# A change to a kernel

A Trainium2 kernel in raw Bass. Each change is traced through the code before it is run; then its result is given, and at the end why.

## The inputs

From the reference program:

~~~python
D_MODEL = 1024
BATCH = 1
SEQ = 256
DEPTH = 2
DEC_BATCH = 1
DEC_SEQ = 1024
PAST_LEN = 128
HEAD_DIM = 64
D_MIX = D_MODEL
D_DIL = 3 * D_MIX // 8
D_NA = D_MIX // 4
D_CONV = D_MIX - D_DIL - D_NA
N_DIL_HEADS = D_DIL // HEAD_DIM
N_NA_HEADS = D_NA // HEAD_DIM
D_IN = 3 * D_MIX
CONV_WIDTH = 3
DIL_BRANCHES = ((128, 1), (512, 4), (2048, 16))
DIL_BLOCK = 128
GRID_W = 64
NA_ROWS = 8
NA_COLS = 16
NA_COL_BLOCK = 16
NA_KEY_COLS = 32
ROPE_THETA = 10000.0
D_FF = -(-8 * D_MODEL // (3 * 256)) * 256
RMS_EPS = 1e-6
kernel_name = 'hybrid_bidir_conv_dilated_natten_encoder'
_drawn_inputs = setup_inputs
def setup_inputs(seed: int = 0) -> dict:
    key = jax.random.key(seed)
    ks = jax.random.split(key, 14)
    nrm = lambda k, shape, scale: jax.random.normal(k, shape, jnp.float32) * scale
    gain = lambda k: 1.0 + 0.05 * jax.random.normal(k, (DEPTH, D_MODEL), jnp.float32)
    return {
        'x_prompt': nrm(ks[0], (BATCH, SEQ, D_MODEL), 1.0),
        'x_sample': nrm(ks[1], (DEC_BATCH, DEC_SEQ, D_MODEL), 1.0),
        'g_pre_mix': gain(ks[2]),
        'w_in': nrm(ks[3], (DEPTH, D_MODEL, D_IN), D_MODEL ** -0.5),
        'conv_w': nrm(ks[4], (DEPTH, CONV_WIDTH, D_CONV), CONV_WIDTH ** -0.5),
        'rpb': nrm(ks[5], (DEPTH, N_NA_HEADS, 2 * NA_ROWS - 1, 2 * NA_COLS - 1), 0.2),
        'w_out': nrm(ks[6], (DEPTH, D_MIX, D_MODEL), D_MIX ** -0.5),
        'g_post_mix': gain(ks[7]),
        'g_pre_ffn': gain(ks[8]),
        'w_gate': nrm(ks[9], (DEPTH, D_MODEL, D_FF), D_MODEL ** -0.5),
        'w_up': nrm(ks[10], (DEPTH, D_MODEL, D_FF), D_MODEL ** -0.5),
        'w_down': nrm(ks[11], (DEPTH, D_FF, D_MODEL), D_FF ** -0.5),
        'g_post_ffn': gain(ks[12]),
    }
def setup_inputs(seed=0):
    import zlib
    import numpy as np
    out = dict(_drawn_inputs(seed))
    spreads = {}
    factors = {}
    for name, (base, spread) in spreads.items():
        noise = np.random.default_rng([zlib.crc32(name.encode()), seed]).standard_normal(out[name].shape)
        drawn = base * np.exp(spread * noise) if base else spread * noise
        out[name] = __import__('jax').numpy.asarray(drawn.astype(out[name].dtype))
    for name, factor in factors.items():
        out[name] = (out[name] * factor).astype(out[name].dtype)
    return out
~~~

## The kernel

This version passes the check below. Parts that the changes do not touch are left out, as marked.

~~~python
from contextlib import ExitStack
import numpy as np
import concourse.bass as bass
from concourse import mybir
F32 = mybir.dt.float32
F32R = mybir.dt.float32r
ALU = mybir.AluOpType
ACT = mybir.ActivationFunctionType
P = 128
DEPTH = 2
D = 1024
KT = D // P
S_SAMPLE, S_PROMPT = 1024, 256
T = S_SAMPLE + S_PROMPT
CHUNKS = ((0, 512), (512, 512), (1024, 256))
NCH = len(CHUNKS)
TILES = T // P
HD = 64
# ... lines 19 to 21 left out
FT = D_FF // P
GRID_W, NA_ROWS, NA_COLS = 64, 8, 16
EPS = 1e-6
SCRATCH = 256
# ... lines 26 to 33 stand in the diff
    if i < 2:
        return 0, 4
    if i >= 6:
        return 4, 4
    return i - 2, 5
NA_UNITS = [(i, h) + na_keys(i) for i in range(TILES) for h in range(2)]
NU = len(DIL_UNITS)
NP = NU // 2
BLOCKS = 5
DIL = (0, 1, 2)
# ... lines 44 to 50 stand in the diff
SUM_BANK = 7
WARM = 20
CONV_AT = (1, 513, S_SAMPLE + 2)
STAGES = FT // 2
# ... lines 55 to 60 stand in the diff
    starts = [0]
    for u in units:
        starts.append(starts[-1] + len(quads(u[3])))
    return starts
class Numbered(dict):
    def __init__(self, keys):
        super().__init__()
        for key in keys:
            assert key not in self, key
# ... lines 70 to 102 left out
for L in range(DEPTH):
# ... lines 104 to 126 left out
LOADED, BEFORE, holder, count = {}, {}, {}, {}
for unit in WEIGHTS:
    s = SLOT[unit]
    count[s] = count.get(s, 0) + 1
# ... lines 131 to 135 left out
def gate_up(L, s, c=None):
# ... lines 137 to 142 left out
def last_stage(L):
    first = first_block(L + 1) if L + 1 < DEPTH else []
# ... lines 145 to 149 left out
    for L in range(DEPTH):
# ... lines 151 to 163 left out
DN_AT = {g: n for n, g in enumerate(DN)}
# ... lines 165 to 173 left out
    for L in range(DEPTH):
# ... lines 175 to 186 left out
for L in range(DEPTH):
# ... lines 188 to 195 left out
def earlier(event):
    same = [ev for ev in EVENTS if ev[1] == event[1]]
    at = same.index(event)
# ... lines 199 to 212 left out
    for L in range(DEPTH):
# ... lines 214 to 225 left out
ON_VECTOR = [(-1, "x", 0), (-1, "x", 1)] + [(2 * L + 1, "x", 0) for L in range(DEPTH - 1)]
# ... lines 227 to 229 left out
Z_LAST = [(2 * DEPTH - 1, "x", c, k) for c in range(NCH) for k in range(KT)]
Z_HALF = Numbered(Z_STEPS + Z_LAST)
Z = Numbered(Z_STEPS + Z_LAST)
XHI = Numbered([q for q in SQUARE if q[1] == "x"])
XLO = Numbered([q for q in SQUARE if q[1] == "x"])
# ... lines 235 to 240 stand in the diff
    inv = (f(1.0) / (f(10000.0) ** (np.arange(0, HD, 2, dtype=f) / f(HD)))).astype(f)
    ang = (np.arange(S_SAMPLE, dtype=f)[None, :] * inv[:, None]).astype(f)
    cos, sin = np.cos(ang).astype(f), np.sin(ang).astype(f)
# ... lines 244 to 252 stand in the diff
    cmask = np.tile(np.where(ok, 0.0, MASKED).astype(f), (2, 1))
    eye_ones = np.concatenate([np.eye(P, dtype=f), np.ones((P, P), f)], 1)
    return np.ascontiguousarray(np.concatenate([cos128, sin128, log, cmask], 1)), eye_ones
def build(nc, xt, w_in, w_out, w_gate, w_up, w_down, gains, conv_w, rpb, tables, small, mixed,
          parked, out):
    with ExitStack() as ctx:
        at = [SCRATCH]
        def place(name, shape, dt=F32, offset=None):
            size = int(np.prod(shape[1:])) * 4
            if offset is None:
                offset, at[0] = at[0], at[0] + (size + 31) // 32 * 32
            assert offset + size <= TOP, (name, offset + size)
            return nc.alloc_sbuf_tensor_at(name, shape, dt, offset=offset)
        XH = [place(f"XH{c}", [P, KT, n], F32R) for c, (t0, n) in enumerate(CHUNKS)]
        x_at = at[0]
        XL = [place(f"XL{c}", [P, KT, n], F32R) for c, (t0, n) in enumerate(CHUNKS)]
        X = [place(f"X{c}", [P, KT, n], offset=x_at + KT * t0 * 4) for c, (t0, n) in enumerate(CHUNKS)]
        RS = place("RS", [P, T])
        w_at = at[0]
        at[0] += 5 * 8192
        EYE = place("EYE", [P, 2 * P])
        ident, ones = EYE[:, 0:P], EYE[:, P:2 * P]
# ... lines 275 to 279 left out
        base = at[0]
        slots = [w_at + 8192 * s for s in range(5)] + \
                [base + o for o in (91168, 57376, 65568, 73760, 82976)]
        WH = [place(f"WH{s}", [P, KT, P], F32R, offset=o) for s, o in enumerate(slots)]
        WL = [place(f"WL{s}", [P, KT, P], F32R, offset=o + 4096) for s, o in enumerate(slots)]
        RAW = [place(f"RAW{s}", [P, KT, P], offset=o + 4096) for s, o in enumerate(slots)]
        QH = place("QH", [P, T], F32R, offset=base)
        QL = place("QL", [P, T], F32R, offset=base + 5120)
        KH = place("KH", [P, T], F32R, offset=base + 10240)
        KL = place("KL", [P, T], F32R, offset=base + 15360)
# ... lines 290 to 311 stand in the diff
        SQ = {k: place(f"SQ{k}", [P, 2, 512], offset=base + o) for k, o in (("y", 40992), ("x", 45088))}
        SS2 = place("SS2", [P, 256], offset=base + 81952)
        SS = {k: place(f"SS{k}", [P, 512], offset=base + o) for k, o in (("y", 49184), ("x", 51232))}
        RT = [place(f"RT{i}", [P, 512], offset=base + 53280 + 2048 * i) for i in range(2)]
        HH = [place(f"HH{t}", [P, T], F32R, offset=base + 57376 + 5120 * t) for t in range(2)]
        HL = [place(f"HL{t}", [P, T], F32R, offset=base + 67616 + 5120 * t) for t in range(2)]
        HF = [place(f"HF{t}", [P, T], offset=base + 67616 + 5120 * t) for t in range(2)]
        SG = place("SG", [P, T], offset=base + 77856)
        PS = ctx.enter_context(nc.psum_tensor("PS", [P, 8, 512], F32))
        def sem(name):
            return ctx.enter_context(nc.semaphore(name))
# ... lines 323 to 331 left out
        s_tab = sem("tab")
        s_log = sem("log")
        s_bias_in = sem("bias_in")
# ... lines 335 to 347 left out
        s_stack_lo = sem("stack_lo")
        s_vt = sem("vt")
        s_vh = sem("vh")
# ... lines 351 to 356 stand in the diff
        s_ptl = sem("ptl")
        s_pv = sem("pv")
        s_recip = sem("recip")
# ... lines 360 to 362 left out
        s_yb = sem("yb")
# ... lines 364 to 379 left out
        s_add = sem("add")
# ... lines 381 to 383 left out
        s_half = sem("half")
# ... lines 385 to 406 left out
            key = (e, kind, c, k)
            return (s_addv, ADD_V[key]) if key[:3] in ON_VECTOR else (s_add, ADD[key])
        def conv_out(c):
# ... lines 410 to 415 stand in the diff
            views = {"k": w_in, "q": w_in, "v": w_in, "c": w_in, "h": w_in, "b": w_in, "o": w_out,
                     "g": w_gate, "u": w_up, "d": w_down}
            def column(kind, i):
                if kind in "kqv":
                    part = "qkv".index(kind)
                    return part * 3 + i if i in DIL else 9 + part * 2 + i - 3
# ... lines 422 to 424 left out
            def load(unit):
                L, kind, i = unit
                s = SLOT[unit]
                if BEFORE[unit] is not None:
                    sp.wait_ge(s_group, final(BEFORE[unit]))
                sp.dma_start(RAW[s][:, :, :].rearrange("p t n -> p (t n)"),
                             views[kind][L, column(kind, i), :, :]).then_inc(s_load[s], 16)
            def chunk_of(flat, c):
                t0, n = CHUNKS[c]
# ... lines 434 to 440 stand in the diff
                sp.wait_ge(s_drained, DRAIN[key])
                if SWAP[key] > 1:
                    sp.wait_ge(s_rope, SWAP[key] - 1)
                SWAP.step(key)
                for q in range(4):
                    o = q ^ 1
                    sp.dma_start(SW[32 * o:32 * o + 32, 0:n], RAW_OF[part][32 * q:32 * q + 32, span(c)]) \
                        .then_inc(s_swap, 16)
            def residual(e, c):
                L = e // 2
                sp.wait_ge(s_group, GROUP[(L, "u", FT - 1, c) if e % 2 else (L, "o", KT - 1, c)])
                if e:
                    sp.wait_ge(s_zst[c], 16 * e)
                src = chunk_of(xt if e == 0 else parked[(e - 1) % 2], c)
                sp.dma_start(X[c][:, :, :].rearrange("p t n -> p (t n)"), src).then_inc(s_res[c], 16)
            def store(e, c):
                sp.wait_ge(s_z, Z[e, "x", c, KT - 1])
# ... lines 458 to 460 left out
            def store_last(e, c):
                n = CHUNKS[c][1]
                for k in range(0, KT, 2):
                    sp.wait_ge(s_z, Z[e, "x", c, k + 1])
                    sp.dma_start(chunk_of(out, c)[:, k * n:(k + 2) * n],
                                 stream(e)[c][:, k:k + 2, :].rearrange("p t n -> p (t n)")) \
                        .then_inc(s_zst[c], 16)
            def taps(L, j):
                if L + j:
                    sp.wait_ge(s_tap, 3 * (3 * L + j))
                sp.dma_start(CW, conv_w[L, j, :, :]).then_inc(s_cw, 16)
# ... lines 472 to 478 stand in the diff
                    rows = slice(1, 15) if half == 0 else slice(0, 14)
                    for h in range(2):
                        sp.dma_start(EB[64 * half:64 * half + 64, h, :, :], rpb[L, 2 * j + h, :, rows, :]) \
                            .then_inc(s_bias_in, 16)
            load((0, "k", 0))
            sp.dma_start(G[:, :], gains).then_inc(s_gains, 16)
            for i in range(4):
                sp.dma_start(ACC[0][:, 2 * i:2 * i + 2, :].rearrange("p t n -> p (t n)"),
# ... lines 487 to 492 left out
            sp.dma_start(EYE[:, :], small).then_inc(s_small, 16)
# ... lines 494 to 496 left out
            for L in range(DEPTH):
# ... lines 498 to 537 left out
                sp.wait_ge(s_stack_lo, STACK_LO[L, "q", 4, 2])
                load((L, "o", 4))
                sp.wait_ge(s_yout, 16 * 4 * (L + 1))
                sp.wait_ge(s_cout, 32 * 2 * (L + 1))
                for c, (t0, n) in enumerate(CHUNKS):
                    sp.wait_ge(s_drained, DRAIN[L, "b", 2, c])
# ... lines 544 to 550 left out
                sp.wait_ge(s_masked, NU * (BLOCKS * L + 5))
                load((L, "o", 7))
                sp.wait_ge(s_pv, NP * (BLOCKS * L + 5))
                load((L, "g", 0))
                sp.wait_ge(s_yb, 2 * TILES * (BLOCKS * L + 5))
# ... lines 556 to 576 left out
                if L + 1 < DEPTH:
# ... lines 578 to 582 left out
                    sp.wait_ge(s_h, HID[L, FT - 1, 2])
# ... lines 584 to 593 left out
            for c in range(NCH):
                sp.wait_ge(s_zst[c], 16 * (2 * DEPTH + (KT // 2 - 1 if c == 2 else 0)))
        @block.gpsimd
        def _(pool):
            def low(unit):
# ... lines 599 to 602 left out
            def add(e, kind, c, k):
# ... lines 604 to 626 left out
            def scale_taps(L, j):
                pool.wait_ge(s_tap, 3 * (3 * L + j + 1))
                for c in range(NCH):
                    own = TA[:, CONV_AT[c] - 1:CONV_AT[c] - 1 + CHUNKS[c][1]]
                    nc.gpsimd.tensor_tensor(own, own, RS[:, span(c)], ALU.mult) \
                        .then_inc(s_scaled_y, SCALED_Y.step((L, j, c)))
            def mixed_low(L, c, m):
                b0, b1 = MIXED_PIECES[m]
                pool.wait_ge(s_mhi, MIXED[L, c, m])
                src = YB[:, span(c)] if b0 == LAST else conv_out(c) if b1 == KT else X[c][:, b0:b1, :]
# ... lines 637 to 639 left out
                nc.gpsimd.tensor_tensor(dst, src, high_part.bitcast(F32), ALU.subtract).then_inc(s_mlo, 1)
# ... lines 641 to 755 left out
        def _(act):
            def high(unit):
# ... lines 758 to 761 left out
            def square(src, e, kind, c, k):
# ... lines 763 to 774 left out
                nc.scalar.activation(dst, src, ACT.Square).then_inc(s_sq, SQUARE.step((e, kind, c, k)))
# ... lines 776 to 798 left out
            def split(L, part, b, c):
                key = (L, part, b, c)
                if b in DIL:
# ... lines 802 to 804 left out
                if part == "k" and c == 0:
                    if b:
                        act.wait_ge(s_scored, NU * (BLOCKS * L + b))
                    else:
                        act.wait_ge(s_xl, XLO[2 * L - 1, "x", 2, KT - 1])
                        for cc in range(NCH) if L else ():
                            act.wait_ge(s_zst[cc], 16 * 2 * L)
# ... lines 812 to 822 stand in the diff
                first = NU * nb
                def exp(u):
                    i, h, k0, nkt = units[u]
                    act.wait_ge(s_masked, first + u + 1)
                    nc.scalar.activation(PR[:, u % 2, 0:nkt * P], PR[:, u % 2, 0:nkt * P], ACT.Exp,
                                         scale=-1.0, bias=NM[:, u % 4:u % 4 + 1],
                                         accum_out=SM[:, u % 4:u % 4 + 1]).then_inc(s_exped, 1)
                def across(pair):
# ... lines 831 to 838 stand in the diff
                    for g, (a, n) in enumerate(quads(units[u][3])):
                        act.wait_ge(s_tp, tp + starts[u] + g + 1)
                        nc.scalar.activation(
                            PT[u % 2][:, 0, a:a + n, :].rearrange("p t q -> p (t q)"),
                            PS[:, 4 + g, 0:n * P], ACT.Copy).then_inc(s_pth, 1)
                    if u + 1 < NU:
                        exp(u + 1)
                    beside(u)
                across(NP - 1)
            def store_block(L, b):
                act.wait_ge(s_yb, 2 * TILES * (BLOCKS * L + b + 1))
                act.dma_start(mixed[b, :, :], YB[:, :]).then_inc(s_yout, 16)
# ... lines 851 to 854 left out
            def mixed_high(L, c, m):
                b0, b1 = MIXED_PIECES[m]
                if b0 == LAST:
                    act.wait_ge(s_yb, 2 * (TILES * (BLOCKS * L + LAST) + min(4 * c + 4, TILES)))
                    src, dst = YB[:, span(c)], XH[c][:, b0, :]
                elif b1 == KT:
                    act.wait_ge(s_drained, DRAIN[L, "b", 2, c])
                    src, dst = conv_out(c), XH[c][:, b0, :]
                else:
                    act.wait_ge(s_mload[c], 32 * (L + 1))
                    src, dst = X[c][:, b0:b1, :], XH[c][:, b0:b1, :]
                nc.scalar.activation(dst, src, ACT.Copy).then_inc(s_mhi, MIXED.step((L, c, m)))
            def out_drain(L, c, i):
                e, n = 2 * L, CHUNKS[c][1]
                ps = PS[:, OUT_BANK(c, i), 0:n]
                act.wait_ge(s_group, GROUP[L, "o", i, c])
                square(ps, e, "y", c, i)
                nc.scalar.activation(YO[c][:, i, :], ps, ACT.Copy).then_inc(s_yo, YO_DONE.step((L, "o", i, c)))
# ... lines 873 to 1087 left out
        def _(dve):
            def add_square(e, kind, c, k):
# ... lines 1090 to 1093 left out
                nc.vector.tensor_tensor(SS[kind][:, 0:n], SS[kind][:, 0:n], SQ[kind][:, k % 2, 0:n],
                                        ALU.add).then_inc(s_addv, ADD_V.step((e, kind, c, k)))
            def step(e, c, k):
# ... lines 1097 to 1102 left out
                if k < KT:
# ... lines 1104 to 1107 left out
                    nc.vector.tensor_tensor(z, z, X[c][:, k, :], ALU.add).then_inc(s_z, Z.step(key))
# ... lines 1109 to 1121 left out
            def drain(L, part, i, c):
# ... lines 1123 to 1136 left out
                ps = PS[:, bank_of(*key), 0:CHUNKS[c][1]]
# ... lines 1138 to 1146 left out
                else:
                    own = TA[:, CONV_AT[c] - 1:CONV_AT[c] - 1 + CHUNKS[c][1]]
                    ins = nc.vector.tensor_tensor(conv_out(c), ps, own, ALU.mult)
                ins.then_inc(s_drained, DRAIN.step(key))
            def rope(L, part, b, c):
                key = (L, part, b, c)
                n = CHUNKS[c][1]
                raw = RAW_OF[part][:, span(c)]
# ... lines 1155 to 1163 left out
                nc.vector.tensor_tensor(raw, raw, SW[:, 0:n], ALU.add).then_inc(s_rope, ROPE.step(key))
            def low(L, part, b, c):
# ... lines 1166 to 1168 left out
                nc.vector.tensor_tensor(dst[:, span(c)], RAW_OF[part][:, span(c)],
                                        high_part[:, span(c)].bitcast(F32), ALU.subtract) \
                    .then_inc(s_stack_lo, STACK_LO.step(key))
            def tap(L, j, n):
                if n == 0:
                    dve.wait_ge(s_cw, 16 * (3 * L + j + 1))
                    dve.wait_ge(s_drained, DRAIN[L, "h", j, 2])
                    nc.vector.tensor_scalar(TA[:, 0:T + 1], TC[:, 1:T + 2], CW[:, 1:2], None, ALU.mult) \
                        .then_inc(s_tap, 1)
                    return
                at = (None, 0, 2)[n]
# ... lines 1180 to 1190 stand in the diff
                units, starts, tp = units_of(b), quad_starts(units_of(b)), TP_BASE[nb]
                first = NU * nb
                def mask(u):
                    i, h, k0, nkt = units[u]
                    if u == 0 and b not in DIL:
                        dve.wait_ge(s_biased, 5 * (2 * L + b - 2))
                    dve.wait_ge(s_scored, first + u + 1)
# ... lines 1198 to 1206 stand in the diff
                    nc.vector.tensor_tensor(YS[0:HD, :, :], ps[:, :, 1, :], YS[0:HD, :, :], ALU.add) \
                        .then_inc(s_summed, 1)
                    dve.wait_ge(s_summed, 2 * (NP * nb + pair) + 1)
                    nc.vector.tensor_tensor(YS[0:HD, :, :], ps[:, :, 0, :], YS[0:HD, :, :], ALU.add) \
                        .then_inc(s_summed, 1)
                def y(pair):
                    i = units[2 * pair][0]
                    if pair == 0 and b:
                        dve.wait_ge(s_yout, 16 * (4 * L + b))
                    dve.wait_ge(s_summed, 2 * (NP * nb + pair + 1))
# ... lines 1217 to 1227 stand in the diff
                    for g, (a, n) in enumerate(quads(units[u][3])):
                        dve.wait_ge(s_pth, tp + starts[u] + g + 1)
                        high = PT[u % 2][:, 0, a:a + n, :].rearrange("p t q -> p (t q)")
                        nc.vector.tensor_tensor(
                            PT[u % 2][:, 1, a:a + n, :].rearrange("p t q -> p (t q)"),
                            PS[:, 4 + g, 0:n * P], high.bitcast(F32), ALU.subtract) \
# ... lines 1234 to 1238 left out
                    if u % 2:
                        a = u % 4 - 1
                        dve.wait_ge(s_exped, first + u + 1)
                        nc.vector.reciprocal(RC[:, :, :], SM[:, a:a + 2].unsqueeze(2).to_broadcast([P, 2, HD])) \
                            .then_inc(s_recip, 1)
                    beside(u)
# ... lines 1245 to 1252 stand in the diff
                t = i if i < 8 else i - 8
                e = 6 + 2 * (na_keys(i)[0] % 8 - t)
                return EB[:, h, e:e + 2 * nkt, :].rearrange("p r k -> p (r k)")
            def masked_biases(L, j):
                dve.wait_ge(s_bias_in, 16 * (9 * L + 4 * (j + 1) + 1))
                e3 = EB[:, :, :, :].rearrange("p h r k -> p (h r) k")
                nc.vector.tensor_tensor(e3, e3, CMASK[:, :].unsqueeze(1).to_broadcast([P, 28, GRID_W]),
                                        ALU.add).then_inc(s_biased, 1)
            def inner_biases(L, j):
# ... lines 1262 to 1265 left out
                nc.vector.memset(IB[0:64, :, 8:10, :], MASKED).then_inc(s_biased, 1)
                nc.vector.memset(IB[64:128, :, 0:1, :], MASKED).then_inc(s_biased, 1)
                nc.vector.memset(IB[64:128, :, 9:10, :], MASKED).then_inc(s_biased, 1)
# ... lines 1269 to 1281 left out
            def accumulate(L, s, c, k):
# ... lines 1283 to 1286 left out
                ps = PS[:, bank_of(*key), 0:CHUNKS[c][1]]
# ... lines 1288 to 1304 left out
            for L in range(DEPTH):
                for c in range(NCH):
                    for part in "qv" if L and c == 0 else "kqv":
                        drain(L, part, 0, c)
                    if c < 2:
                        rope(L, "k", 0, c)
                        if c:
                            low(L, "k", 0, 0)
                            low(L, "q", 0, 0)
                        rope(L, "q", 0, c)
                low(L, "k", 0, 1)
                low(L, "q", 0, 1)
                for b in range(BLOCKS):
                    nb = BLOCKS * L + b
                    steps = fill_steps(L, b)
                    cover = cover_groups(L, b)
                    if b == LAST:
# ... lines 1322 to 1328 stand in the diff
                        if L:
                            dve.wait_ge(s_zst[2], 16 * 2 * L)
                        for col in (0, S_SAMPLE + 1, T + 2):
                            nc.vector.memset(TC[:, col:col + 1], 0.0).then_inc(s_edge, 1)
                        dve.wait_ge(s_log, 16 * (L + 1))
# ... lines 1334 to 1443 left out
        def _(pe):
# ... lines 1445 to 1448 left out
            def tiles(key, ts, order=tuple(range(KT))):
                c, s = key[3], SLOT[key[:3]]
                out = PS[:, bank_of(*key), 0:CHUNKS[c][1]]
                for t in ts:
                    k = order[t]
                    last = products(out, WH[s][:, k, :], WL[s][:, k, :], XH[c][:, k, :], XL[c][:, k, :],
                                    t == 0, t == KT - 1)
                if t == KT - 1:
                    last.then_inc(s_group, GROUP.step(key))
# ... lines 1458 to 1464 left out
            def sum_squares(e, kind, c):
# ... lines 1466 to 1468 left out
                for j in range(CHUNKS[c][1] // P):
                    last = nc.tensor.matmul(PS[:, SUM_BANK, j:j + 1], sums(e, kind, c)[:, j * P:(j + 1) * P],
                                            ones[:, 0:1], start=True, stop=True)
                last.then_inc(s_sumd, SUMMED.step((e, kind, c)))
            def spread(e, kind, c):
                pe.wait_ge(s_inverted, INVERTED[e, kind, c])
                for j in range(CHUNKS[c][1] // P):
                    last = nc.tensor.transpose(PS[:, SUM_BANK, j * P:(j + 1) * P],
                                               RI[:, j:j + 1].to_broadcast([P, P]), ident)
                last.then_inc(s_spread, SPREAD.step((e, kind, c)))
# ... lines 1479 to 1501 left out
            def cover(L, b, c, ts=range(KT)):
                key = (L,) + COVER[b] + (c,)
                if ts[0] == 0:
# ... lines 1505 to 1507 left out
                            pe.wait_ge(s_rstd, RSTD[2 * L - 1, "x", 2])
                        else:
                            drained((L, "vq"[c], 0, 1))
# ... lines 1511 to 1522 stand in the diff
                units, starts, tp = units_of(b), quad_starts(units_of(b)), TP_BASE[nb]
                first = NU * nb
                def scores(pair):
                    i, _, k0, nkt = units[2 * pair]
                    if pair:
# ... lines 1528 to 1533 stand in the diff
                            for h in range(2):
                                own = slice(HD * h, HD * h + HD)
                                last = nc.tensor.matmul(PS[:, 2 * h + a // 4, 0:n * P],
# ... lines 1537 to 1542 stand in the diff
                    pe.wait_ge(s_exped, first + u + 1)
                    if u:
                        pe.wait_ge(s_ptl, tp + starts[u])
                    else:
                        drained((L,) + COVER[b] + (1,))
                    for g, (a, n) in enumerate(quads(nkt)):
                        for j in range(n):
                            last = nc.tensor.transpose(
                                PS[:, 4 + g, j * P:(j + 1) * P],
                                PR[:, u % 2, (a + j) * P:(a + j + 1) * P], ident)
                        last.then_inc(s_tp, 1)
                def values(pair):
                    i, _, k0, nkt = units[2 * pair]
# ... lines 1556 to 1565 stand in the diff
                    pe.wait_ge(s_recip, NP * nb + pair + 1)
                    pe.wait_ge(s_summed, 2 * (NP * nb + pair + 1))
                    nc.tensor.transpose(PS[:, Y_BANK, 0:P], RC[:, :, :].rearrange("p h d -> p (h d)"), ident) \
                        .then_inc(s_rb, 1)
                steps, holder = fill_steps(L, b), (L,) + COVER[b] + (2,)
                def fill(u):
# ... lines 1572 to 1574 left out
                    if t0 == 0:
                        before = fill_groups(L, b).index(key)
                        drained(fill_groups(L, b)[before - 1] if before else holder)
# ... lines 1578 to 1588 stand in the diff
                    turn(u)
                    if u % 2 == 0 and u + 2 < NU:
                        scores(u // 2 + 1)
# ... lines 1592 to 1598 left out
                values(NP - 1)
# ... lines 1600 to 1604 left out
            def output_group(L, c, i, ts):
# ... lines 1606 to 1610 left out
                if i == 0:
                    pe.wait_ge(s_mlo, MIXED[L, c, len(MIXED_PIECES) - 1 if ts[-1] > 3 else 1])
# ... lines 1613 to 1627 left out
            def gate_up_group(key, event=None):
# ... lines 1629 to 1631 left out
                first = n % (2 * FT * NCH)
                if first < 4:
                    pe.wait_ge(s_yo, YO_DONE[L, "o", first + 2, 2])
# ... lines 1635 to 1639 left out
            def down_groups(L, s, c):
# ... lines 1641 to 1643 left out
                for k in range(KT):
                    key = (L, "d", s, c, k)
                    at = DN_AT[key]
                    if at % (STAGES * NCH * KT) >= 3:
                        pe.wait_ge(s_acc, ACC_DONE[DN[at - 3]])
                    for t in range(2):
                        w = SLOT[L, "d", 2 * s + t]
                        last = products(PS[:, bank_of(*key), 0:n], WH[w][:, k, :], WL[w][:, k, :],
                                        HH[t][:, t0:t0 + n], HL[t][:, t0:t0 + n], t == 0, t == 1)
                    last.then_inc(s_group, GROUP.step(key))
# ... lines 1654 to 1730 left out
def bank_of(L, kind, i, c, k=0):
# ... lines 1732 to 1740 left out
def kernel(x_prompt, x_sample, g_pre_mix, w_in, conv_w, rpb, w_out, g_post_mix,
# ... lines 1742 to 1748 left out
    def units(w):
# ... lines 1750 to 1758 left out
    tables, small = constants()
# ... lines 1760 to 1765 left out
    parked = [nc.dram_tensor(f"parked{i}", [P, KT * T], F32, kind="Internal").ap() for i in range(2)]
# ... lines 1767 to 1773 left out
~~~

## The check

Each version is built for the chip and then run in the instruction-level simulator with its race detector on. The run must end, and the outputs must be finite and agree with the reference within bounds. A version can fail by a data race, a semaphore race, a deadlock, NaN or inf, wrong values, a read of memory that it has not written, or a refusal by the build. The simulator fills memory that was never written with NaN and refuses most reads of bytes that still belong to an earlier tile.

## Change 1, to the kernel above

~~~diff
--- before.py
+++ after.py
@@ -26,8 +26,10 @@
 MASKED = -1e30
 SCALE = HD ** -0.5
 TOP = 229247
-DIL_UNITS = [(i, h, 0, 8) for i in range(8) for h in range(2)] + \
+DIL_UNITS = [(i, h, 4 * (i // 4), 6) for i in range(8) for h in range(2)] + \
             [(i, h, 8, 2) for i in (8, 9) for h in range(2)]
+STEP = 4
+HALF_S = S_SAMPLE // 2
 def na_keys(i):
     if i >= 8:
         return 8, 2
@@ -44,7 +46,8 @@
 LAST = 4
 MIXED_ORDER = (0, 1, 2, 3, 5, 6, 7, LAST)
 MIXED_PIECES = ((0, 2), (2, 4), (5, 7), (7, 8), (LAST, LAST + 1))
-VBANKS = ((0, 0, 4), (1, 4, 4), (3, 8, 2))
+V_TILES = ((0, 0, (0, 1, 2, 3)), (1, 0, (4, 5, 6, 7)), (3, 0, (8, 9)))
+V_STEPPED = ((2, 0, ((0, 1), (1, 1), (2, 1), (3, 1))), (6, 0, ((0, 0), (1, 0))), (6, 2 * P, ((2, 0), (3, 0))))
 FILL_BANK = 7
 Y_BANK = 6
 COVER_BANKS = (5, 4, FILL_BANK)
@@ -55,6 +58,14 @@
 END = STAGES - 1
 def quads(nkt):
     return [(a, min(4, nkt - a)) for a in range(0, nkt, 4)]
+def half_of(i):
+    return divmod(i, STEP)
+def v_groups(b):
+    return V_TILES + V_STEPPED if b in DIL else V_TILES
+LOG_BESIDE = (HALF_S + 3, HALF_S + 3 + P + 3)
+LOG_STEPPED = (LOG_BESIDE[1] + P + 3, LOG_BESIDE[1] + P + 3 + P)
+LOG_PROMPT = LOG_STEPPED[1] + P
+NLOG = LOG_PROMPT + 3 * P
 def units_of(b):
     return DIL_UNITS if b in DIL else NA_UNITS
 def quad_starts(units):
@@ -235,6 +246,9 @@
 TP_BASE = [0]
 for nb in range(DEPTH * BLOCKS):
     TP_BASE.append(TP_BASE[-1] + quad_starts(units_of(nb % BLOCKS))[-1])
+V_BASE = [0]
+for nb in range(DEPTH * BLOCKS):
+    V_BASE.append(V_BASE[-1] + len(v_groups(nb % BLOCKS)))
 MIXED = Numbered([(L, c, n) for L in range(DEPTH) for c in range(NCH) for n in range(len(MIXED_PIECES))])
 def constants():
     f = np.float32
@@ -244,9 +258,18 @@
     cos, sin = (np.concatenate([t, t[:, :S_PROMPT]], 1) for t in (cos, sin))
     cos128 = np.concatenate([cos] * 4, 0)
     sin128 = np.concatenate([-sin, sin, -sin, sin], 0)
-    d = np.abs(np.arange(1920)[None, :] - 896 - np.arange(P)[:, None])
-    count = (d <= 64).astype(int) + ((d % 4 == 0) & (d <= 256)) + (d % 16 == 0)
-    log = np.where(count > 0, np.log(np.maximum(count, 1)), MASKED).astype(f)
+    q = np.arange(P)[:, None]
+    def log_count(d):
+        d = np.abs(d)
+        count = (d <= 64).astype(int) + ((d % 4 == 0) & (d <= 256)) + (d % 16 == 0)
+        return np.where(count > 0, np.log(np.maximum(count, 1)), MASKED).astype(f)
+    own = np.arange(HALF_S + 3)[None, :] - 3 - STEP * q
+    beside = [np.arange(P + 3)[None, :] - 3 + first - STEP * q for first in (HALF_S, -P)]
+    stepped = [STEP * (np.arange(P)[None, :] + first - q) for first in (P, -P)]
+    prompt = np.arange(3 * P)[None, :] - P - q
+    log = np.concatenate([log_count(own)] + [np.where(d % STEP, log_count(d), f(MASKED)) for d in beside]
+                         + [log_count(d) for d in stepped] + [log_count(prompt)], 1)
+    assert log.shape[1] == NLOG
     qc = np.arange(GRID_W)
     start = np.clip(qc - NA_COLS // 2, 0, GRID_W - NA_COLS)
     ok = (qc[None, :] >= start[:, None]) & (qc[None, :] < start[:, None] + NA_COLS)
@@ -290,22 +313,24 @@
         V = place("V", [P, TILES, 2, P], F32R, offset=base + 20480)
         YB = place("YB", [P, T], offset=base + 30720)
         TC = place("TC", [P, T + 4], offset=base + 35840)
-        PR = place("PR", [P, 2, 1024], offset=base + 40992)
-        pt = (w_at + 4 * 8192, base + 49184)
-        PT = [place(f"PT{i}", [P, 2, 8, P], F32R, offset=o) for i, o in enumerate(pt)]
+        PR = place("PR", [P, 2, 6 * P], offset=base + 40992)
+        pt = (w_at + 4 * 8192, base + 51232)
+        PT = [place(f"PT{i}", [P, 2, 6, P], F32R, offset=o) for i, o in enumerate(pt)]
+        VS = [place(f"VS{i}", [P, n, 2, P], F32R, offset=o)
+              for i, (n, o) in enumerate(((4, base + 47136), (2, w_at + 4 * 8192 + 6144), (2, base + 95872)))]
         RAW_OF = {part: place("R" + part, [P, T], offset=base + 57376 + 5120 * n)
                   for n, part in enumerate("kqv")}
         TA = place("TA", [P, T + 4], offset=base + 72736)
         SW = place("SW", [P, 512], offset=base + 77888)
-        TAB = place("TAB", [P, 2 * T + 1920], offset=base + 79936)
+        TAB = place("TAB", [P, 2 * T + NLOG], offset=base + 79936)
         COS, SIN, LOG = TAB[:, 0:T], TAB[:, T:2 * T], TAB[:, 2 * T:]
         CMASK = place("CMASK", [P, GRID_W], offset=base + 82080)
         EB = place("EB", [P, 2, 14, GRID_W], offset=base + 82976)
         IB = place("IB", [P, 2, 10, GRID_W], offset=base + 90176)
-        STAT = place("STAT", [P, 16], offset=base + 97856)
-        NM, SM, CW = STAT[:, 0:4], STAT[:, 4:8], STAT[:, 12:15]
-        YS = place("YS", [P, 2, P], offset=base + 97920)
-        RC = place("RC", [P, 2, HD], offset=base + 98944)
+        STAT = place("STAT", [P, 16], offset=base + 97920)
+        NM, SM, NM_OWN, CW = STAT[:, 0:4], STAT[:, 4:8], STAT[:, 8:12], STAT[:, 12:15]
+        YS = place("YS", [P, 2, P], offset=base + 97984)
+        RC = place("RC", [P, 2, HD], offset=base + 99008)
         YO = [place(f"YO{c}", [P, KT, CHUNKS[c][1]], offset=base + o)
               for c, o in enumerate((0, 16384, 32768))]
         ACC = [place(f"ACC{c}", [P, KT, n], offset=base + KT * t0 * 4) for c, (t0, n) in enumerate(CHUNKS)]
@@ -351,6 +376,7 @@
         s_vl = sem("vl")
         s_scored = sem("scored")
         s_masked = sem("masked")
+        s_own = sem("own")
         s_exped = sem("exped")
         s_tp = sem("tp")
         s_pth = sem("pth")
@@ -410,6 +436,17 @@
             return TC[:, CONV_AT[c]:CONV_AT[c] + CHUNKS[c][1]]
         def span(c):
             return slice(CHUNKS[c][0], CHUNKS[c][0] + CHUNKS[c][1])
+        def stepped(flat, half, r):
+            return flat[:, HALF_S * half:HALF_S * half + HALF_S].rearrange("p (j r) -> p r j", r=STEP)[:, r, :]
+        def v_home(g, tiles):
+            return V[:, tiles[0]:tiles[0] + len(tiles), :, :] if g < len(V_TILES) else VS[g - len(V_TILES)][:, :, :, :]
+        def values_of(b, i, k0, a, h):
+            if b not in DIL or i >= 8 or a < 4:
+                return V[:, k0 + a, h, :]
+            half, r = half_of(i)
+            if a == 4:
+                return V[:, 4 - half, h, :]
+            return VS[0][:, r, h, :] if half == 0 else VS[1 + r // 2][:, r % 2, h, :]
         block = ctx.enter_context(nc.Block())
         @block.sync
         def _(sp):
@@ -434,7 +471,7 @@
                 return flat[:, KT * t0:KT * (t0 + n)]
             def load_tables(L):
                 sp.dma_start(TAB[:, 0:2 * T], tables[:, 0:2 * T]).then_inc(s_tab, 16)
-                sp.dma_start(LOG, tables[:, 2 * T:2 * T + 1920]).then_inc(s_log, 16)
+                sp.dma_start(LOG, tables[:, 2 * T:2 * T + NLOG]).then_inc(s_log, 16)
             def swap(L, part, b, c):
                 n = CHUNKS[c][1]
                 key = (L, part, b, c)
@@ -472,7 +509,7 @@
             def biases(L, j):
                 if j == 0:
                     sp.wait_ge(s_rope, ROPE[L, "q", 2, 2])
-                    sp.dma_start(CMASK[:, :], tables[:, 2 * T + 1920:]).then_inc(s_bias_in, 16)
+                    sp.dma_start(CMASK[:, :], tables[:, 2 * T + NLOG:]).then_inc(s_bias_in, 16)
                 else:
                     sp.wait_ge(s_masked, NU * (BLOCKS * L + 3 + j))
                 for half in range(2):
@@ -812,11 +849,11 @@
                 dst = KH if part == "k" else QH
                 nc.scalar.activation(dst[:, span(c)], RAW_OF[part][:, span(c)], ACT.Copy) \
                     .then_inc(s_stack_hi, STACK_HI.step(key))
-            def split_v(nb):
-                for g, (bank, a, n) in enumerate(VBANKS):
-                    act.wait_ge(s_vt, 3 * nb + g + 1)
-                    ps = PS[:, bank, 0:n * P].rearrange("p (t h d) -> p t h d", h=2, d=HD)
-                    nc.scalar.activation(V[:, a:a + n, :, 0:HD], ps, ACT.Copy).then_inc(s_vh, 1)
+            def split_v(nb, which):
+                for g, (bank, at, ts) in list(enumerate(v_groups(nb % BLOCKS)))[which]:
+                    act.wait_ge(s_vt, V_BASE[nb] + (g + 1 if g < 4 else len(v_groups(nb % BLOCKS))))
+                    ps = PS[:, bank, at:at + len(ts) * P].rearrange("p (t h d) -> p t h d", h=2, d=HD)
+                    nc.scalar.activation(v_home(g, ts)[:, :, :, 0:HD], ps, ACT.Copy).then_inc(s_vh, 1)
             def attention(L, b, beside):
                 nb = BLOCKS * L + b
                 units, starts, tp = units_of(b), quad_starts(units_of(b)), TP_BASE[nb]
@@ -831,8 +868,9 @@
                     act.wait_ge(s_pv, NP * nb + pair + 1)
                     ps = PS[HD:P, Y_BANK, :].rearrange("p (h m q) -> p h m q", h=2, m=2)
                     nc.scalar.activation(YS[0:HD, :, :], ps[:, :, 0, :], ACT.Copy).then_inc(s_across, 1)
-                split_v(nb)
+                split_v(nb, slice(0, 4))
                 exp(0)
+                split_v(nb, slice(4, None))
                 for u in range(NU):
                     if u and u % 2 == 0:
                         across(u // 2 - 1)
@@ -1180,11 +1218,12 @@
                 dve.wait_ge(s_tap, 3 * (3 * L + j) + n)
                 nc.vector.scalar_tensor_tensor(TA[:, 0:T + 1], TC[:, at:at + T + 1], CW[:, at:at + 1],
                                                TA[:, 0:T + 1], ALU.mult, ALU.add).then_inc(s_tap, 1)
-            def split_v(nb):
-                for g, (bank, a, n) in enumerate(VBANKS):
-                    dve.wait_ge(s_vh, 3 * nb + g + 1)
-                    ps = PS[:, bank, 0:n * P].rearrange("p (t h d) -> p t h d", h=2, d=HD)
-                    nc.vector.tensor_tensor(V[:, a:a + n, :, HD:P], ps, V[:, a:a + n, :, 0:HD].bitcast(F32),
+            def split_v(nb, which):
+                for g, (bank, at, ts) in list(enumerate(v_groups(nb % BLOCKS)))[which]:
+                    dve.wait_ge(s_vh, V_BASE[nb] + g + 1)
+                    ps = PS[:, bank, at:at + len(ts) * P].rearrange("p (t h d) -> p t h d", h=2, d=HD)
+                    home = v_home(g, ts)
+                    nc.vector.tensor_tensor(home[:, :, :, HD:P], ps, home[:, :, :, 0:HD].bitcast(F32),
                                             ALU.subtract).then_inc(s_vl, 1)
             def attention(L, b, table, beside, last_cover):
                 nb = BLOCKS * L + b
@@ -1198,9 +1237,26 @@
                     if u >= 2:
                         dve.wait_ge(s_tp, tp + starts[u - 1])
                     ps = PS[:, 2 * (u % 2):2 * (u % 2) + 2, :].rearrange("p b n -> p (b n)")
+                    if b in DIL and i < 8:
+                        mask_halves(u, ps)
+                        return
                     nc.vector.tensor_tensor_reduce(PR[:, u % 2, 0:nkt * P], ps[:, 0:nkt * P],
                                                    table(i, h, nkt), -1.0, 3e38, ALU.add, ALU.min,
                                                    NM[:, u % 4:u % 4 + 1]).then_inc(s_masked, 1)
+                def mask_halves(u, ps):
+                    i, n = units[u][0], u % 4
+                    half, r = half_of(i)
+                    low, high = LOG_BESIDE[half] + 3 - r, LOG_STEPPED[half]
+                    nc.vector.tensor_tensor_reduce(PR[:, u % 2, 0:HALF_S], ps[:, 0:HALF_S],
+                                                   LOG[:, 3 - r:3 - r + HALF_S], -1.0, 3e38, ALU.add, ALU.min,
+                                                   NM_OWN[:, n:n + 1]).then_inc(s_own, 1)
+                    dve.wait_ge(s_own, 16 * (DIL[-1] + 1) * L + 16 * b + u + 1)
+                    other = slice(HALF_S, HALF_S + 2 * P)
+                    tab = LOG[:, low:2 * high - low].rearrange("p (m n) -> p m n", m=2)[:, :, 0:P]
+                    nc.vector.tensor_tensor_reduce(PR[:, u % 2, other].rearrange("p (m n) -> p m n", m=2),
+                                                   ps[:, other].rearrange("p (m n) -> p m n", m=2),
+                                                   tab, -1.0, NM_OWN[:, n:n + 1], ALU.add, ALU.min,
+                                                   NM[:, n:n + 1]).then_inc(s_masked, 1)
                 def add_parts(pair):
                     dve.wait_ge(s_across, NP * nb + pair + 1)
                     ps = PS[0:HD, Y_BANK, :].rearrange("p (h m q) -> p h m q", h=2, m=2)
@@ -1217,11 +1273,13 @@
                     dve.wait_ge(s_rb, NP * nb + pair + 1)
                     for h in range(2):
                         own = slice(HD * h, HD * h + HD)
-                        nc.vector.tensor_tensor(YB[own, i * P:(i + 1) * P], PS[own, Y_BANK, 0:P], YS[0:HD, h, :],
+                        to = stepped(YB, *half_of(i)) if b in DIL and i < 8 else YB[:, i * P:(i + 1) * P]
+                        nc.vector.tensor_tensor(to[own, :], PS[own, Y_BANK, 0:P], YS[0:HD, h, :],
                                                 ALU.mult).then_inc(s_yb, 1)
                 mask(0)
                 mask(1)
                 drain(*last_cover)
+                split_v(nb, slice(4, None))
                 for u in range(NU):
                     if u > 1 and u % 2:
                         y(u // 2 - 1)
@@ -1245,8 +1303,8 @@
                 add_parts(NP - 1)
                 y(NP - 1)
             def dil_table(i, h, nkt):
-                t = i if i < 8 else i - 8
-                return LOG[:, 896 - P * t:896 - P * t + nkt * P]
+                at = LOG_PROMPT + P * (9 - i)
+                return LOG[:, at:at + nkt * P]
             def na_table(i, h, nkt):
                 if 2 <= i < 6:
                     return IB[:, h, :, :].rearrange("p r k -> p (r k)")
@@ -1322,7 +1380,7 @@
                         masked_biases(L, 1)
                         inner_biases(L, 1)
                     drain(*cover[0])
-                    split_v(nb)
+                    split_v(nb, slice(0, 4))
                     drain(*cover[1])
                     if b == 0:
                         dve.wait_ge(s_sq, SQUARE[2 * L - 1, "x", 2, KT - 1])
@@ -1511,12 +1569,12 @@
                     elif c == 2:
                         drained(fill_groups(L, b - 1)[-1])
                 tiles(key, ts)
-            def turn_v(nb):
-                for bank, a, n in VBANKS:
-                    for j in range(n):
-                        t = a + j
-                        last = nc.tensor.transpose(PS[:, bank, j * P:(j + 1) * P],
-                                                   RAW_OF["v"][:, t * P:(t + 1) * P], ident)
+            def turn_v(nb, which):
+                raw = RAW_OF["v"]
+                for bank, at, ts in v_groups(nb % BLOCKS)[which]:
+                    for j, t in enumerate(ts):
+                        src = raw[:, t * P:(t + 1) * P] if t in range(TILES) else stepped(raw, t[1], t[0])
+                        last = nc.tensor.transpose(PS[:, bank, at + j * P:at + (j + 1) * P], src, ident)
                     last.then_inc(s_vt, 1)
             def attention(L, b):
                 nb = BLOCKS * L + b
@@ -1528,6 +1586,9 @@
                         pe.wait_ge(s_masked, first + 2 * pair)
                     if pair in (0, 4, 8):
                         pe.wait_ge(s_stack_lo, STACK_LO[(L, "k", b, 1) if pair == 0 else (L, "q", b, pair // 4)])
+                    if b in DIL and i < 8:
+                        scores_halves(pair)
+                        return
                     for a, n in quads(nkt):
                         keys = slice((k0 + a) * P, (k0 + a + n) * P)
                         for m, (q, k) in enumerate(((QH, KH), (QH, KL), (QL, KH))):
@@ -1537,6 +1598,19 @@
                                                         q[own, i * P:(i + 1) * P], k[own, keys],
                                                         start=m == 0, stop=m == 2)
                                 if m == 2 and a + n == nkt:
+                                    last.then_inc(s_scored, 1)
+                def scores_halves(pair):
+                    half, r = half_of(units[2 * pair][0])
+                    for part, (bank, at, n) in enumerate(((0, 0, HALF_S), (1, 0, P), (1, P, P))):
+                        for m, (q, k) in enumerate(((QH, KH), (QH, KL), (QL, KH))):
+                            keys = (k[:, HALF_S * half:HALF_S * half + HALF_S],
+                                    k[:, (4 - half) * P:(5 - half) * P], stepped(k, 1 - half, r))[part]
+                            for h in range(2):
+                                own = slice(HD * h, HD * h + HD)
+                                last = nc.tensor.matmul(PS[:, 2 * h + bank, at:at + n],
+                                                        stepped(q, half, r)[own, :], keys[own, :],
+                                                        start=m == 0, stop=m == 2)
+                                if m == 2 and part == 2:
                                     last.then_inc(s_scored, 1)
                 def turn(u):
                     i, h, k0, nkt = units[u]
@@ -1556,10 +1630,12 @@
                     if nb + pair:
                         pe.wait_ge(s_yb, 2 * (NP * nb + pair))
                     pe.wait_ge(s_ptl, tp + starts[2 * pair + 2])
+                    if pair == 0:
+                        pe.wait_ge(s_vl, V_BASE[nb + 1])
                     for h in range(2):
                         for a in range(nkt):
                             last = nc.tensor.matmul(PS[:, Y_BANK, 2 * P * h:2 * P * h + 2 * P],
-                                                    V[:, k0 + a, h, :], PT[h][:, :, a, :],
+                                                    values_of(b, i, k0, a, h), PT[h][:, :, a, :],
                                                     start=a == 0, stop=a == nkt - 1)
                     last.then_inc(s_pv, 1)
                 def spread_recip(pair):
@@ -1578,11 +1654,15 @@
                         pe.wait_ge(s_lo, SPLIT[key[:3]])
                     tiles(key, range(t0, t1))
                 drained((L, "v", b, 2))
-                turn_v(nb)
+                turn_v(nb, slice(0, 4))
                 cover(L, b, 1)
-                pe.wait_ge(s_vl, 3 * nb + 3)
+                pe.wait_ge(s_vl, V_BASE[nb] + min(4, len(v_groups(b))))
                 scores(0)
                 cover(L, b, 2)
+                if b in DIL:
+                    if nb:
+                        pe.wait_ge(s_yb, 2 * NP * nb)
+                    turn_v(nb, slice(4, None))
                 for u in range(NU):
                     if u and u % 2 == 0:
                         values(u // 2 - 1)
~~~

### Trace

1. The hunks, in order.
- DIL_UNITS: sample units get 6 key tiles instead of 8, k0 = 4*(i//4). `STEP`, `HALF_S` are new.
- VBANKS becomes V_TILES (banks 0, 1, 3) plus V_STEPPED (bank 2; bank 6 at 0 and at 256).
- Helpers, LOG offsets, NLOG, V_BASE, and a new log table.
- Layout: PR and PT shrink, VS0 to VS2 are new, STAT/YS/RC move by 64 bytes, NM_OWN takes STAT 8:12.
- `s_own`; helpers `stepped`, `v_home`, `values_of`; the LOG and CMASK loads use NLOG.
- ACT and DVE `split_v` run in two parts; DVE gets `mask_halves`, a stepped y and a new `dil_table`.
- PE gets `turn_v` in two parts, `scores_halves`, and new s_vl and s_yb waits.

2. Units. There are still 16 + 4 = 20, so NU = 20 and NP = 10. `quads(6)` = [(0,4),(4,2)], two quads as with 8 tiles, so TP_BASE and `starts` stay consistent. PT holds 6 tiles; dilated units need 6 and natten units at most 5. PR has 768 columns per parity, and `exp` reads 0:768. These sizes agree.

3. Bytes from base.
- PR 40992 + 6144 = 47136. VS0 + 4096 = 51232. PT1 + 6144 = 57376, where the raw k buffer begins.
- PT0 takes 6144 of slot 4, and VS1 the remaining 2048.
- NLOG: LOG_BESIDE (515, 646), LOG_STEPPED (777, 905), LOG_PROMPT 1033, total 1417. The table's parts give 515 + 131 + 131 + 128 + 128 + 384 = 1417.
- TAB ends at 79936 + 4*3977 = 95844, below VS2 at 95872. VS2 ends at 97920 = STAT; YS 97984; RC 99008 to 99520.
- Nothing live overlaps. RC's end grows 64 bytes. The printed part of base is 256 + 81920 + 5120 + 40960 + 1024 = 129280, so lines 275 to 279 may add up to 447 bytes under TOP. Those lines are left out, and the total cannot be formed.

4. Does the table match the keys? Partition j of unit (half, r) is token 512*half + 4j + r.
- Own half: `LOG[:, 3 - r:...]` column n gives n - r - 4j, right.
- Beside, half 0: key tile 4, 512 + n - r - 4j; half 1: tile 3, -128 + n - r - 4j. Multiples of 4 are masked there because the stepped part carries them.
- Stepped: 4*(n ± 128 - j), the other half's tokens of the same r.
- Distances not divisible by 4 count only to 64, and one tile covers that.
- Prompt: i = 8 starts at 1033 + 128, giving n - q; i = 9 at 1033, giving n - 128 - q.

Each contributing key is counted exactly once.

5. The two-block view `LOG[:, low:2 * high - low]`. Half 0, r = 0: low 518, high 777, block 259, end 1036. Half 1, r = 3: low 646, high 905, block 259, end 1164. Both blocks start where intended and lie inside 1417.

6. Mask chain. The first reduce leaves min(-(s + log)) over 512 columns in NM_OWN. The second starts from `NM_OWN[:, n:n + 1]` and yields the overall minimum in NM, which `exp` with scale -1 needs. The same-engine read is closed by the s_own wait: block b of layer L expects 48L + 16b + u + 1, and u runs 0 to 15, so 1, 8 and 16 all match. Only one input is from PSUM. Whether the call accepts a [P,1] operand as start value the Trainium skill does not say; pointer scalars exist on this engine.

7. Scores. Part 0 writes 512 columns in bank 2h; parts 1 and 2 write bank 2h+1 at 0 and 128. Does part 2's start spoil part 1? Part 1 has finished its three matmuls, and by the Trainium skill's PSUM page a start clears bits, not data. The scored increment sits on the last matmul of each h, and matmuls complete in order. Pair 0 waits for low k chunk 1, pair 4 for q chunk 1; half 0 is chunk 0 and half 1 is chunk 1, so operands exist.

8. V counts. A dilated block has 6 groups, a natten block 3. ACT waits V_BASE + g + 1 for g < 4, then for all 6. DVE waits V_BASE + g + 1 on s_vh. PE waits 4 (or 3) before scores and V_BASE[nb+1] before the first values, so bank 6 is evacuated before values write it. Slice(4, None) is empty for natten blocks. `t in range(TILES)` with a tuple is simply False. `values_of`: half 0, r reads VS0[r] = (r, half 1); half 1 reads VS1 or VS2 = (r, half 0). These match `turn_v`.

9. Bank reuse. Bank 2 at `turn_v`: the previous block's turn(19) waited on s_exped, which follows mask(19), the last reader. In block 0, `drained((L, "v", b, 2))` follows the other first-block drains on DVE. Bank 6: the new wait `2 * NP * nb` covers the previous block's last y.

10. Bank 6 between ACT and DVE. DVE's g = 4 reads bank 6 columns 0:256 after ACT's first of the two copies. ACT's g = 5 then reads columns 256:512 with no wait on s_vl. The two reads can overlap in one bank on all quadrants. The PSUM page says that reads against reads collide on the chip. For bytes, there is no race: no write is concurrent, since g >= 4 waits for the transposes of all six groups. Whether the check reports a read beside a read is not shown. This stays open.

11. Lifetimes of VS. Rewrites in block b+1 wait on transposes that follow block b's values on PE. VS0 lies over the x squares and y sums; in block 0 its write follows the drain of v chunk 2, but the drain's wait on the norm is in left-out lines. VS1 follows cover 2 on PE. VS2 lies in a slot that STAT also occupies.

12. Raw v is now read later, by the second `turn_v`. Later DVE drains sit behind `split_v(nb, slice(4, None))`, which waits through s_vh on those transposes. The three cover drains come before it; COVER is left out, so whether one targets raw v cannot be settled.

13. Deadlock? PE's second `turn_v` needs only the previous block's y. ACT runs exp(0) before its second part; exp(0) needs mask(0), which DVE runs before its own second part. The chain ends.

14. Weighing. Indices, table, counts and bytes all agree. The riskiest new access is the bank 6 evacuation: against PE it is closed by the wait for all groups and by `V_BASE[nb + 1]`, while the ACT and DVE read overlap remains possible as a bank conflict. The pointer start value and the 64-byte growth are smaller doubts. The forecast is a pass, with a bank conflict as the first alternative.

Verdict before the run: it passes the check (chance of passing: 64 in 100).

### Result

The version failed with a data race.

~~~text
PsumBankConflict: PSUM bank conflict (core 0): DVE READ(PS) and the earlier Activation READ(PS) both use PSUM bank 6, partitions 0-31, and nothing orders them: the earlier instruction is Activation instruction #70 and engine DVE is only synchronized with Activation instructions through #69.
Prior Instruction I-2266 : ACT Activation wait:S[vt]>=6 out=[dt.float32r@VS2_106_set:[[512, 128], [128, 4], [1, 64]]] in=[dt.float32@PS_set+3328:[[4096, 128], [1, 256]], 0, 1, 0] func=ActivationFunctionType.Copy  update:S[vh]++1
Current Instruction I-5573 : DVE TensorTensor wait:S[vh]>=5 out=[dt.float32r@VS1_105_set+64:[[512, 128], [128, 4], [1, 64]]] in=[dt.float32@PS_set+3072:[[4096, 128], [1, 256]], dt.float32@VS1_105_set:[[512, 128], [128, 4], [1, 64]]] op=AluOpType.subtract  update:S[vl]++1
~~~

## Trying a fix

Step 10 found this: PS+3328, read at `s_vt` 6, is ACT's sixth copy, bank 6 column 256; PS+3072, read at `s_vh` 5, is DVE's fifth group, same bank. DVE must wait for both ACT copies before either bank 6 read.

~~~diff
--- before.py
+++ after.py
@@ -1221,5 +1221,5 @@
             def split_v(nb, which):
                 for g, (bank, at, ts) in list(enumerate(v_groups(nb % BLOCKS)))[which]:
-                    dve.wait_ge(s_vh, V_BASE[nb] + g + 1)
+                    dve.wait_ge(s_vh, V_BASE[nb] + (g + 1 if g < 4 else len(v_groups(nb % BLOCKS))))
                     ps = PS[:, bank, at:at + len(ts) * P].rearrange("p (t h d) -> p t h d", h=2, d=HD)
                     home = v_home(g, ts)
~~~

For the last two groups DVE now waits for `V_BASE[nb] + 6`, so both ACT reads of bank 6 have ended. ACT reaches them after `exp(0)`, which needs only the earlier `mask(0)`, so no cycle arises. ACT touches bank 6 again only after `s_pv`, behind `V_BASE[nb + 1]` on `s_vl`. A hidden fault could remain in the reuse of VS0 to VS2 or the pointer start value; a pass is likelier. Chance of passing: 73 in 100.

The patched version passed the check.

The run confirms the order added to `split_v`: the bank 6 reads are now ordered and the check passes; the patched version was not run on a chip. The patch cures the fault and gives up the overlap of DVE's fifth group with ACT's sixth copy. "DVE must wait" is too strong: ACT's sixth copy could wait on `s_vl` instead. "only after `s_pv`" holds for the printed attention lines; beyond them it is a guess.

## Why change 1 failed

The deciding rule is the Trainium skill's PSUM page: two engines may not access one bank and quadrant at once, reads against reads and disjoint columns included. Before the change each `VBANKS` entry had a bank of its own (0, 1, 3), so one wait per group on `s_vh` kept the engines apart. A chip would be harmed if the reads overlap: that page measured ScalarE-read with VectorE-read raising `PSUM_COLLISION`, with wrong data.

The trace in hindsight. Step 10 found the exact pair, bank and columns, then went wrong in leaving it undecided: "Whether the check reports a read beside a read is not shown. This stays open." Step 14 then called it only "possible" and forecast a pass. The printed list of what fails a version does not name PSUM bank conflicts, but the PSUM page that step 10 cited makes the overlap a fault, and the result reports it as a data race. No printed line orders the two reads, so the fault was there to be concluded.

Step 8's counts are true. Its "V_BASE + g + 1" shows that DVE's fifth read waits for ACT's fifth copy only; ACT's wait for all six is on `s_vt` and orders its copies after the transposes, not against DVE.

Step 6's doubt about the [P,1] start value, step 3's open total, and the left-out lines of steps 11 and 12 go with code that the patched version keeps; none made it fail.

To carry over. When a change packs two evacuation groups into one PSUM bank, and one engine's step follows another's per group, check that every access of one engine to that bank is ordered, before or after, against every access of the other in the same quadrant. Either engine may be the one that waits: the second for the first's later groups, or the first for the second's earlier ones. Reads by two engines at the same time in one bank and quadrant collide even at disjoint columns.
